# A change to a kernel

A Trainium2 kernel in raw Bass. Each change is traced through the code before it is run; then its result is given, and at the end why.

## The inputs

From the reference program:

~~~python
D_MODEL = 1024
BATCH = 1
SEQ = 128
DEPTH = 2
DEC_BATCH = 1
DEC_SEQ = 256
PAST_LEN = 128
GRID_W = 64
C_CONV = 256
CONV_W = 31
C_FNO = 256
FNO_GROUPS = 4
FNO_GW = C_FNO // FNO_GROUPS
N_HEADS = 8
HEAD_DIM = 64
C_RWKV = N_HEADS * HEAD_DIM
G_RANK = 128
W_RANK = 64
A_RANK = 64
N_DIR = 2
N_BRANCH = 3
D_FF = 2816
N_EXPERTS = 8
TOP_K = 2
D_FF_E = 1408
N_DENSE = (DEPTH + 1) // 2
N_MOE = DEPTH // 2
RMS_EPS = 1e-6
LN_EPS = 1e-5
GN_EPS = 64e-5
OFF_CONV = 0
OFF_FNO = OFF_CONV + 2 * C_CONV
OFF_RWKV = OFF_FNO + C_FNO
N_SHIFT = 3 * C_RWKV + G_RANK + N_DIR * (W_RANK + A_RANK)
OFF_GATE = OFF_RWKV + N_SHIFT
D_IN = OFF_GATE + N_BRANCH * D_MODEL
kernel_name = "hybrid_conv_fnet_rwkv7_diffusion_step"
~~~

The reference program's inputs, by name, type and shape:

~~~text
x_prompt: float32 [1, 128, 1024]
x_sample: float32 [1, 256, 1024]
state_rwkv: float32 [1, 2, 2, 8, 64, 64]
c: float32 [1, 1024]
c_ctx: float32 [1024]
norm1: float32 [2, 1024]
norm2: float32 [2, 1024]
w_ada: float32 [2, 1024, 6144]
b_ada: float32 [2, 6144]
w_in: float32 [2, 1024, 5760]
dw_w: float32 [2, 31, 256]
dw_b: float32 [2, 256]
conv_ln_g: float32 [2, 256]
conv_ln_b: float32 [2, 256]
w_conv_out: float32 [2, 256, 1024]
w_fno_out: float32 [2, 256, 1024]
shift_mu: float32 [2, 1920]
g_up: float32 [2, 128, 512]
dec_w0: float32 [2, 2, 512]
dec_up: float32 [2, 2, 64, 512]
iclr_a0: float32 [2, 2, 512]
iclr_up: float32 [2, 2, 64, 512]
k_k: float32 [2, 512]
k_a: float32 [2, 512]
r_k: float32 [2, 8, 64]
gn_g: float32 [2, 512]
gn_b: float32 [2, 512]
w_rwkv_out: float32 [2, 512, 1024]
w_o: float32 [2, 1024, 1024]
ffn_w_gate: float32 [1, 1024, 2816]
ffn_w_up: float32 [1, 1024, 2816]
ffn_w_down: float32 [1, 2816, 1024]
w_router: float32 [1, 1024, 8]
b_router: float32 [1, 8]
moe_w_gate: float32 [1, 8, 1024, 1408]
moe_w_up: float32 [1, 8, 1024, 1408]
moe_w_down: float32 [1, 8, 1408, 1024]
final_norm: float32 [1024]
~~~

## The kernel

This version passes the check below. Parts that the changes do not touch are left out, as marked.

~~~python
from contextlib import ExitStack
import numpy as np
import concourse.bass as bass
from concourse import mybir
P = 128
DM, DEPTH = 1024, 2
TP, TS = 128, 256
T = TP + TS
SEG = ((0, TP), (TP, T))
KD = DM // P
GRID, CONV_W = 64, 31
CC, CF, CR = 256, 256, 512
HD, NH = 64, 8
NM = CR // P
# ... lines 15 to 28 left out
E_PIECES = [(which, 2 * k, 2, c0, n) for c0, n in CHUNKS for which in ("moe_w_gate", "moe_w_up") for k in range(KD // 2)]
# ... lines 30 to 32 left out
E_RAW, E_PARTS = NPC // 2, 4
# ... lines 34 to 47 left out
def tables():
# ... lines 49 to 55 left out
    out["eps"] = np.tile(np.array([1e-6, 1e-5, 64e-5, 0.0]), (P, 1))
# ... lines 57 to 62 left out
    for name, n in (("p", TP), ("s", TS)):
        t = np.arange(n)
        ang = 2 * np.pi * (np.outer(t, t) % n) / n
        scale = 1.0 / np.sqrt(n * HD)
# ... lines 67 to 85 left out
    at, n = {}, 0
    for k, v in tables().items():
        at[k] = (n, v.shape[1])
# ... lines 89 to 121 left out
        last = transpose(psum[6 + c % 2][:, k * P:(k + 1) * P], eprod[:, (k0 + k) * P:(k0 + k + 1) * P])
# ... lines 123 to 134 left out
def build(nc, dram, outs, marks):
    yp, ys, new_state = outs
    tcol, ncols = table_columns()
    with ExitStack() as ctx:
# ... lines 139 to 141 left out
        psum = [ctx.enter_context(nc.psum_tensor(f"bank{i}", [P, 512], F32)) for i in range(8)]
# ... lines 143 to 152 left out
        xT = cut("xT", o, KD * T).rearrange("p (k t) -> p k t", k=KD); o += KD * T
# ... lines 154 to 164 left out
        hT = cut("hT", o, KD * T).rearrange("p (k t) -> p k t", k=KD); o += KD * T
        low_end = o
        second = cut("second", o, ncols - n_first); o += ncols - n_first
        RING, SLOT = 6, 4 * 256
# ... lines 169 to 194 left out
        sq = cut("sq", o, KD * T).rearrange("p (k t) -> p k t", k=KD)
# ... lines 196 to 209 left out
        rs = cut("rs", o, T); o += 1024
# ... lines 211 to 254 left out
        ident, ones, heads, before, iota = (tab(k) for k in ("ident", "ones", "heads", "before", "iota"))
# ... lines 256 to 259 left out
        eps = {v: tab("eps")[:, i:i + 1] for i, v in enumerate((1e-6, 1e-5, 64e-5))}
# ... lines 261 to 284 left out
        def at(name, *key):
            return sem(name).h, marks.get((name,) + key, 1)
        class Counts:
            def __init__(self, steps):
                self.steps = steps
            def up(self, name, *key, by=1):
                s = sem(name)
                s.n += by
                marks[(name,) + key] = s.n
                if by == 1:
                    self.last = (s.h, s.n)
                return s.h, by
            def step(self):
                return self.up(self.steps)
            def read(self, *job):
                name = f"bank_free{marks.get(('bank',) + job, 0)}"
                self.last = at(name, *job)
                return sem(name).h, 1
            def fill(self, *job):
                return self.up(f"bank_full{marks[('bank',) + job]}", *job)
            def latest(self):
                return self.last
        def bank(*job):
            return psum[marks.get(("bank",) + job, 0)]
        def filled(*job):
            return at(f"bank_full{marks.get(('bank',) + job, 0)}", *job)
        def drained(*job):
            return at(f"bank_free{marks.get(('bank',) + job, 0)}", *job)
# ... lines 313 to 315 left out
        def add(key, src, last):
# ... lines 317 to 377 left out
        def _(sp):
            S = Counts("sync_step")
            for n, (key, (src, k, w), last) in enumerate(blocks):
# ... lines 381 to 387 left out
                if n >= RING:
# ... lines 389 to 391 left out
                    elif prev[0] == "ada":
# ... lines 393 to 395 left out
                dst = ring[n % RING][:, 0:k * w].rearrange("p (k n) -> p k n", k=k)
                sp.dma_start(dst, src).then_inc(*S.up(f"block_in{n % RING}", *key, by=16))
# ... lines 398 to 400 left out
            def expert_weights(e, job):
                for n, (name, k0, kn, c0, w) in enumerate(E_PIECES):
                    if n >= E_RAW and job is None:
                        sp.wait_ge(sem("e_rest").h, n - E_RAW + 1)
                    elif n >= E_RAW:
                        sp.wait_ge(sem("e_rest").h, job * NPC + n - E_RAW + 1)
                    elif job is not None:
                        sp.wait_ge(sem("e_rest").h, (job - 1) * NPC + n - E_RAW + NPC + 1)
                    src = dram[name][0, e].rearrange("(k p) n -> p k n", p=P)[:, k0:k0 + kn, c0:c0 + w]
                    dst = e_raw[n % E_RAW][:, 0:kn * w].rearrange("p (k n) -> p k n", k=kn)
                    sp.dma_start(dst, src).then_inc(sem(e_landed(n)).h, 16)
# ... lines 412 to 421 left out
        def _(pe):
# ... lines 423 to 430 left out
            def begin(*job, use=None):
                b = jobs[0] % 4 if use is None else use
                jobs[0] += use is None
                marks[("bank",) + job] = b
                if b in prev_job:
                    pe.wait_ge(*at(f"bank_free{b}", *prev_job[b]))
                used_for(b, *job)
                return psum[b]
            def transpose(out, src, n=P):
                return pe.transpose(out, src, ident[0:n, 0:n])
            def mm(out, lhsT, rhs, start, stop):
                return pe.matmul(out, lhsT, rhs, start=start, stop=stop)
            def tile(out, w, rhs, kn=KD):
                for k in range(kn):
                    last = mm(out, w(k), rhs(k), k == 0, k == kn - 1)
# ... lines 446 to 448 left out
            def vectors(l):
                b = begin("vec", l)
# ... lines 451 to 453 left out
                last.then_inc(*E.fill("vec", l))
            vectors(0)
            pe.wait_ge(*at("x_in"))
            for k in range(KD):
                b = begin("xt", k)
                for j in range(3):
                    last = transpose(b[:, j * P:(j + 1) * P], xin[:, j, k * P:(k + 1) * P])
                last.then_inc(*E.fill("xt", k))
            for l in range(1, DEPTH):
                pe.wait_ge(*at(f"rows_in{l}"))
# ... lines 464 to 474 stand in the diff
                    key_ = key + (half,)
                    pe.wait_ge(*at(f"block_in{slot_of[key_]}", *key_))
                    slots.append(ring[slot_of[key_]][:, 0:min(kn, 4) * n].rearrange("p (k n) -> p k n", n=n))
                return lambda k, h: slots[k // 4][:, k % 4, h * P:(h + 1) * P]
            def three(out, w, x, i, k, start, stop):
                wr, wl, xr, xl = w[0][:, i], w[1][:, i], x[0][:, k], x[1][:, k]
                mm(out, wr, xr, start, False)
                mm(out, wr, xl, False, False)
                return mm(out, wl, xr, False, stop)
            def dense(job, phase, l, first=False):
                b = begin(*job)
# ... lines 486 to 496 left out
                last.then_inc(*E.fill(*job))
            def ada(l, i):
                if l > 0 and i % 4 == 0:
                    pe.wait_ge(*at("ada_copied", l - 1, i // 4))
                for half in range(2):
# ... lines 502 to 506 left out
                    for k in range(4):
                        for j in range(4):
                            last = mm(psum[4 + i // 4][32 * j:32 * j + 32, (i % 4) * P:(i % 4 + 1) * P],
# ... lines 510 to 513 left out
            def ada_turn(l, groups):
                for g in groups:
                    b = begin("adaT", l, g)
# ... lines 517 to 519 left out
                    last.then_inc(*E.fill("adaT", l, g))
            for l in range(DEPTH):
# ... lines 522 to 527 left out
                parts_left = [(l, i) for i in range(4, 12)] + [(l + 1, i) for i in range(4 if l + 1 < DEPTH else 0)]
                next_ada = (1 for l_, i in parts_left for _ in ada(l_, i))
                def meanwhile(n):
                    for _ in range(n):
                        if next(next_ada, None) is None:
                            for _ in range(FILL):
                                mm(psum[7][:, 0:P], ident, ident, True, True)
# ... lines 535 to 542 left out
                b = begin("kks", l)
                pe.wait_ge(*at("ksq_ready", l))
                some = heads[:, 48:80]
                for m in range(NM):
                    last = mm(b[32 * m:32 * m + 32, 0:T], some, ksq[:, m, :], True, True)
                last.then_inc(*E.fill("kks", l))
                meanwhile(1)
                def lowrank(d):
# ... lines 551 to 554 left out
                    for which in range(2):
                        for m in range(NM):
                            b = begin("low", l, d, which, m)
                            mm(b[:, 0:T], low[r, which, m * P:(m + 1) * P], z[r, 13 + which, :], True, True)\
                                .then_inc(*E.fill("low", l, d, which, m))
                lowrank(0)
                meanwhile(1)
                for m in range(NM):
# ... lines 563 to 566 left out
                    mm(b[:, 0:T], tab("spread")[g, :], ksq[g, 0, :], True, True).then_inc(*E.fill("kkn", l, m))
                for m in range(4, 6):
                    pe.wait_ge(*drained("cf", l, m))
                for j in range(NCP):
# ... lines 571 to 574 left out
                    last.then_inc(*E.fill("fno1", l, j))
                meanwhile(1)
                for j in range(NCP):
                    pe.wait_ge(*drained("fno1", l, j))
                for m in range(2):
# ... lines 580 to 586 left out
                    last.then_inc(*E.fill("fno2", l, m))
                meanwhile(5)
                def conv_norm(w):
# ... lines 590 to 594 left out
                    last.then_inc(*E.fill("cln", l, w))
                for d in range(2):
# ... lines 597 to 602 left out
                    for cp in range(NCP):
                        for i in range(3 if d == 0 else 2):
# ... lines 605 to 608 left out
                            last.then_inc(*E.fill("tok", l, d, cp, i))
                    for cp in range(NCP):
                        for hp in range(NH // 2):
# ... lines 612 to 622 left out
                            last.then_inc(*E.fill("pair", l, d, cp, hp))
# ... lines 624 to 629 left out
                    last.then_inc(*E.fill("s0", l, d))
                    meanwhile(2)
                    quads = [slice(64 * par, 64 * par + 64) for par in range(2)]
                    for lev in range(1, LEVELS + 1):
                        for u in range(NCP + 1):
                            if u < NCP:
# ... lines 636 to 638 left out
                                else:
                                    pe.wait_ge(*drained("D", l, d, lev - 1, u))
# ... lines 641 to 643 left out
                                last.then_inc(*E.fill("X", l, d, lev, u))
                            if u > 0:
# ... lines 646 to 649 left out
                                pe.wait_ge(*drained("X", l, d, lev, w))
# ... lines 651 to 660 left out
                                last.then_inc(*E.fill(*job))
# ... lines 662 to 672 left out
                    for i, step in enumerate(steps(d)):
                        b = bank("W", l, d, i)
                        if i == 0:
                            pe.wait_ge(*drained("s0", l, d))
                        else:
                            for c in steps(d)[i - 1]:
                                if nxt(d, c) != "end":
                                    pe.wait_ge(*drained("S", l, d, c))
# ... lines 681 to 714 left out
                        pe.wait_ge(*drained("U", l, d, i))
                        into_state(0, lambda q, c, h: U[q, u_slot(c), h, :], False)
                        meanwhile(2 if d == 0 else 1)
                    pe.wait_ge(*drained("U", l, d, len(steps(d)) - 1))
                    for cp in range(NCP):
# ... lines 720 to 734 left out
                        last.then_inc(*E.fill("Y", l, d, cp))
                    b = begin("sf", l, d)
                    pe.wait_ge(*drained("S", l, d, 1 - d))
                    for m in range(NM):
                        last = transpose(b[0:64, m * P:(m + 1) * P], Sfin[:, m, :])
                    last.then_inc(*E.fill("sf", l, d))
# ... lines 741 to 743 left out
                def gates(pos, src, kn):
                    b_ = BRANCHES[pos]
                    for m in range(KD):
# ... lines 747 to 750 left out
                        tile(b[:, 0:T], lambda k: wb(k, m % 2), lambda k: src[:, k, :], kn).then_inc(*E.fill("br", l, b_, m))
# ... lines 752 to 754 left out
                for m in range(2):
                    pe.wait_ge(*drained("fno2", l, m))
# ... lines 757 to 759 left out
                for cp in range(NCP):
# ... lines 761 to 765 left out
                    last.then_inc(*E.fill("yt", l, cp))
                for m in range(NM):
# ... lines 768 to 770 left out
                    mm(b[:, 0:T], heads, tmp4[1][:, m * T:(m + 1) * T], True, True).then_inc(*E.fill("bon", l, m))
                for m in range(NM):
                    b = begin("gup", l, m)
                    mm(b[:, 0:T], low[:, 2, m * P:(m + 1) * P], z[:, 12, :], True, True).then_inc(*E.fill("gup", l, m))
                for m in range(NM):
                    pe.wait_ge(*drained("gup", l, m))
# ... lines 777 to 799 left out
            pe.wait_ge(*at("h2_ready", DEPTH - 1))
            pe.wait_ge(*at("h_odd", DEPTH - 1, 1, 3))
# ... lines 802 to 804 left out
            last.then_inc(*E.fill("logit"))
            def turn_tokens(ks):
                for k in ks:
# ... lines 808 to 811 left out
                    last.then_inc(*E.fill("htok", k))
# ... lines 813 to 819 left out
            last.then_inc(*E.fill("logit_turned"))
# ... lines 821 to 829 left out
            last.then_inc(*E.fill("rank"))
# ... lines 831 to 837 left out
            def e_piece(i, n, x, k_out):
# ... lines 839 to 841 left out
                for k in range(kn):
                    for c0 in range(0, w, 512):
# ... lines 844 to 847 left out
                        mm(out, x[1][:, k0 + k, :], wr[:, cols_], False, False)
                        last = mm(out, x[0][:, k0 + k, :], wl[:, cols_], False, stop)
                last.then_inc(s("e_used"), 1)
            def gather(part):
                for k in range(KD):
                    b = psum[2 - 2 * part + k // 4]
                    for j in range(3):
                        last = mm(b[:, (k % 4) * P:(k % 4 + 1) * P], hT_parts[part][:, j, k * P:(k + 1) * P], sel[:, j, :], j == 0, j == 2)
                    if k % 4 == 3:
                        last.then_inc(s("e_gather"), 1)
            def slots(i):
                for j in range(3):
                    transpose(psum[4][:, j * P:(j + 1) * P], sel[:, j, :].bitcast(F32))
                for j in range(3):
                    last = mm(psum[5][:, 0:1], sel[:, j, :].bitcast(F32), wsel[:, j:j + 1], j == 0, j == 2)
                last.then_inc(s("e_selT_full"), 1)
            def scatter(i, n_):
# ... lines 865 to 870 left out
                mm(psum[6 + half][:, :], selT[:, j, :], ey[0][:, cols_], True, False)
                mm(psum[6 + half][:, :], selT[:, j, :], ey[1][:, cols_], False, True).then_inc(s("e_sc"), 1)
# ... lines 873 to 876 left out
            for k in range(6):
                pe.wait_ge(*drained("htok", k))
# ... lines 879 to 881 left out
            with pe.Fori(0, njobs) as i:
                pe.wait_ge(s("e_hG"), i * 4 + 4)
                for c in range(3):
# ... lines 885 to 887 left out
                    for n in range(c * CHUNK_PIECES, (c + 1) * CHUNK_PIECES):
                        which = int(E_PIECES[n][0] == "moe_w_up")
                        e_piece(i, n, hG, lambda k, c0: (psum[2 * (c % 2) + which], k == 0, k == KD - 1))
# ... lines 891 to 896 left out
                for n in range(3 * CHUNK_PIECES, NPC):
# ... lines 898 to 909 left out
                    elif n == GATHER_AT[1]:
                        gather(1)
            for n_ in range(6):
                scatter(njobs, n_)
            for m in range(4):
                prev_job.pop(m, None)
            pe.wait_ge(*at("yacc_ready"))
            for k in range(KD):
                b = begin("ey", k)
                for j in range(3):
# ... lines 920 to 926 stand in the diff
                    for k in range(4):
                        last = transpose(b[:, k * P:(k + 1) * P], sq[:, 4 * half + k, j * P:(j + 1) * P])
                    last.then_inc(*E.fill("yo", j, half))
        @block.scalar
        def _(act):
            E = Counts("act_step")
            a = act.activation
            act.dma_start(first, dram["tables"][:, 0:n_first]).then_inc(*E.up("first_in", by=16))
# ... lines 935 to 946 left out
            for l in range(1, DEPTH):
# ... lines 948 to 955 left out
            def vectors(l):
# ... lines 957 to 960 left out
                ins.then_inc(*E.read("vec", l))
# ... lines 962 to 966 left out
            for k in range(KD):
                act.wait_ge(*filled("xt", k))
                a(xT[:, k, :], bank("xt", k)[:, 0:T], ACT.Copy).then_inc(*E.read("xt", k))
            for l in range(1, DEPTH):
# ... lines 971 to 975 left out
            def squares(l, which):
                for i in range(4):
                    m = 2 * i + 1
                    if which == 1:
                        act.wait_ge(*drained("o", l, m))
                    elif l == DEPTH:
                        act.wait_ge(*drained("ey", m))
                    elif l > 0 and m < 4:
                        act.wait_ge(*at(f"bank_free{m}", "fdown", l - 1, m))
                    elif l > 0:
                        act.wait_ge(*at("fdown_done", l - 1))
                    elif i == 0:
                        act.wait_ge(*E.latest())
# ... lines 989 to 995 stand in the diff
                if n in posted:
                    return
                posted.add(n)
                act.wait_ge(*at(f"block_in{slot_of[block]}", *block))
                if n >= NSLOT:
                    prev, _, _, job = pieces[n - NSLOT]
                    act.wait_ge(*(filled(*job) if job else at("piece_used", *prev)))
# ... lines 1003 to 1009 left out
            allowed = []
            def start_phase(*kinds):
                allowed[:] = kinds
                n = min(i for i, p in enumerate(pieces) if p[0][:2] == kinds[0])
                for i in range(n, n + NSLOT):
                    convert(i)
            def rounded(phase, l, g, src):
# ... lines 1017 to 1023 stand in the diff
                                    bias=mods[:, l, 24 * which + k, s_:s_ + 1], scale=modAs[:, l, which, k, s_:s_ + 1])
                        ins.then_inc(*E.up("h2_ready" if which else "h_ready", l))
                    if which == 0 or l % 2 == 0:
                        act.wait_ge(*E.latest())
                        for g in (2 * i, 2 * i + 1):
                            act.wait_ge(*at("h_odd", l, which, g))
                            rounded("ffn" if which else "z", l, g, hT[:, 2 * g:2 * g + 2, :])
            for l in range(DEPTH):
# ... lines 1032 to 1038 left out
                for m in range(NZ):
                    ahead("z", l, m)
                    act.wait_ge(*filled("z", l, m))
                    a(z[:, m, :], bank("z", l, m)[:, 0:T], ACT.Copy).then_inc(*E.read("z", l, m))
                for m in range(6):
# ... lines 1044 to 1048 left out
                    elif m < 4:
# ... lines 1050 to 1052 left out
                    ins.then_inc(*E.read("cf", l, m))
# ... lines 1054 to 1059 left out
                a(ksq[:, 0, :], bank("kks", l)[:, 0:T], ACT.Sqrt).then_inc(*E.read("kks", l))
                def lowrank(d):
                    if d == 1:
                        act.wait_ge(*filled("Y", l, 0, NCP - 1))
                    for which, name in enumerate(("dec_w0", "iclr_a0")):
                        for m in range(NM):
                            act.wait_ge(*filled("low", l, d, which, m))
                            ins = a(tmp4[which][:, m * T:(m + 1) * T], bank("low", l, d, which, m)[:, 0:T], ACT.Sigmoid,
                                    bias=v(name, l, NM * d + m))
                            ins.then_inc(*E.read("low", l, d, which, m))
                    act.wait_ge(*E.latest())
                    for m in range(NM):
                        ins = a(BK[:, 1, m, :], tmp4[1][:, m * T:(m + 1) * T], ACT.Identity, bias=oneka[:, m:m + 1],
                                scale=v("k_a", l, m))
                    ins.then_inc(*E.up("BK_gain", l, d))
                def exps(d):
# ... lines 1076 to 1078 left out
                    a(pc, tot, ACT.Exp, scale=-DECAY).then_inc(*E.step())
                    a(tmp4[0], tmp4[0], ACT.Exp, scale=-DECAY).then_inc(*E.up("E1_ready", l, d))
                    act.wait_ge(*E.latest())
                    a(tmp4[other(d)], tmp4[L], ACT.Exp, scale=-DECAY).then_inc(*E.up("E2_ready", l, d))
                    act.wait_ge(*E.latest())
                    a(tmp4[L], tmp4[L], ACT.Exp, scale=DECAY).then_inc(*E.up("E3_ready", l, d))
                lowrank(0)
                for j in range(NCP):
                    act.wait_ge(*filled("fno1", l, j))
                    a(fno_z[:, j, :, :], bank("fno1", l, j)[:, :].rearrange("p (m w) -> p m w", m=2), ACT.Copy)\
                        .then_inc(*E.read("fno1", l, j))
                for m in range(2):
                    act.wait_ge(*filled("fno2", l, m))
                    a(fnT[:, m, :], bank("fno2", l, m)[:, 0:T], ACT.Copy).then_inc(*E.read("fno2", l, m))
                exps(0)
                for d in range(2):
# ... lines 1095 to 1098 left out
                    for cp in range(NCP):
                        for i in range(3 if d == 0 else 2):
                            act.wait_ge(*filled("tok", l, d, cp, i))
                            dst = tok[:, i, cp, :] if i < 2 else vtok[:, cp, :]
                            a(dst, bank("tok", l, d, cp, i)[:, :], ACT.Copy).then_inc(*E.read("tok", l, d, cp, i))
# ... lines 1104 to 1108 left out
                    ins.then_inc(*E.read("s0", l, d))
                    for lev in range(1, LEVELS + 1):
                        for u in range(NCP):
# ... lines 1112 to 1115 left out
                            a(Xs[n % 2], bank("X", l, d, lev, u)[:, :], ACT.Copy).then_inc(*E.read("X", l, d, lev, u))
# ... lines 1117 to 1119 left out
                    for i, step in enumerate(steps(d)):
# ... lines 1121 to 1124 left out
                        a(Wb[i % 2][q, :], bank("W", l, d, i)[q, :], ACT.Copy).then_inc(*E.read("W", l, d, i))
                    if d == 0:
                        for cp in range(NCP):
                            act.wait_ge(*filled("Y", l, d, cp))
                            a(Y[:, cp, :], bank("Y", l, d, cp)[:, :], ACT.Copy).then_inc(*E.read("Y", l, d, cp))
# ... lines 1130 to 1133 left out
                    a(so, bank("sf", l, d)[0:64, :], ACT.Copy).then_inc(*E.read("sf", l, d))
# ... lines 1135 to 1142 left out
                for i in range(3 * KD):
# ... lines 1144 to 1148 left out
                    elif i >= 8:
                        act.wait_ge(*drained("br", l, BRANCHES[0], m))
                    a(gsig(i), bank("gate", l, b_, m)[:, 0:T], ACT.Sigmoid).then_inc(*E.read("gate", l, b_, m))
                    if i == 0:
                        act.wait_ge(*drained("cln", l, 0))
# ... lines 1154 to 1157 left out
                    if i == 3:
# ... lines 1159 to 1162 left out
                        a(cq[:, 0, :], bank("cln", l, 1)[:, 0:T], ACT.Sqrt, bias=eps[1e-5], scale=1.0 / CC)\
                            .then_inc(*E.read("cln", l, 1))
# ... lines 1165 to 1167 left out
                    if b_ == 2 and m == 1 and l + 1 < DEPTH:
                        for i in range(NM):
                            act.wait_ge(*drained("gup", l, i))
# ... lines 1171 to 1184 left out
                if l % 2 == 0:
                    for m in range(KF + 1):
                        if m < KF:
                            ahead("fg", l, m)
                            act.wait_ge(*filled("fg", l, m))
                            if m >= 3:
                                act.wait_ge(*drained("fu", l, m - 3))
                            a(fsig[m % 3], bank("fg", l, m)[:, 0:T], ACT.Sigmoid).then_inc(*E.up("fsig_ready", l, m))
                            ahead("fu", l, m)
                        if m > 0:
                            act.wait_ge(*drained("fu", l, m - 1))
# ... lines 1196 to 1208 left out
            for i in range(2):
                a(rt[:, R_P + 3 * i:R_P + 3 * i + 3], rt[:, R_D:R_D + 3], ACT.Sigmoid, scale=1.0 if i == 0 else -1.0)\
# ... lines 1211 to 1213 left out
            def e_round(i, n0, n1):
                for n in range(n0, n1):
# ... lines 1216 to 1219 left out
                    elif n % E_RAW < E_AHEAD:
# ... lines 1221 to 1234 left out
            with act.Fori(0, njobs) as i:
                def e_turn(c):
                    act.wait_ge(s("e_pT_full"), i * 3 + c + 1)
                    src, dst, _ = e_turned(psum, eprodT, c)
                    a(dst, src, ACT.Copy).then_inc(s("e_pT"), 1)
# ... lines 1240 to 1260 left out
                for half in range(2):
                    a(ey[0][:, half * 512:(half + 1) * 512], psum[4 + half][:, :], ACT.Copy, scale=wslot).then_inc(s("e_eyr"), 1)
            squares(DEPTH, 0)
            root(DEPTH, 0)
            for j in range(3):
                for half in range(2):
                    act.wait_ge(*filled("yo", j, half))
                    a(htok[:, j, half * 512:(half + 1) * 512], bank("yo", j, half)[:, :], ACT.Copy)\
                        .then_inc(*E.read("yo", j, half))
                act.wait_ge(*E.latest())
                dst = yp[0] if j == 0 else ys[0][(j - 1) * P:j * P, :]
                act.dma_start(dst, htok[:, j, :]).then_inc(*E.up("out_stored", "y", j, by=16))
        @block.vector
        def _(dve):
            E = Counts("dve_step")
            tt, ts, stt = dve.tensor_tensor, dve.tensor_scalar, dve.scalar_tensor_tensor
            M, A, SUB = ALU.mult, ALU.add, ALU.subtract
            dve.memset(condp, 0.0).then_inc(*E.step())
            dve.wait_ge(*E.latest())
            for i in range(2):
                dve.wait_ge(*at("cond_sig", i))
# ... lines 1282 to 1295 stand in the diff
                            for s_, (t0, t1) in enumerate(SEG):
                                ins = ts(hT[:, k, t0:t1], hT[:, k, t0:t1], modAs[:, l, which, k, s_:s_ + 1],
                                         mods[:, l, 24 * which + k, s_:s_ + 1], M, A)
# ... lines 1299 to 1309 stand in the diff
                    if job(m)[0] == "fdown":
                        dve.wait_ge(*at("piece_used", "fd", l, KF - 1, m // 4))
                    else:
                        dve.wait_ge(*filled(*job(m)))
                    for s_, (t0, t1) in enumerate(SEG):
                        ins = stt(xT[:, m, t0:t1], src[:, t0:t1], mods[:, l, gate + m, s_:s_ + 1], xT[:, m, t0:t1], M, A)
                        if s_ == 0:
                            ins.then_inc(*E.step())
# ... lines 1318 to 1322 left out
                    else:
                        ins.then_inc(*E.read(*job(m)))
# ... lines 1325 to 1337 left out
            def modulation(l, groups):
                ba = v("b_ada", l, 0, 48)
                for g in groups:
# ... lines 1341 to 1346 left out
                    ins.then_inc(*E.read("adaT", l, g))
                dve.wait_ge(*E.latest())
                for which, g, name in ((0, 0, "norm1"), (1, 2, "norm2")):
                    for s_ in range(2 if g in groups else 0):
                        stt(modAs[:, l, which, :, s_], mods[:, l, 24 * which + 8:24 * which + 16, s_], 1.0,
                            v(name, l, 0, 8), A, M).then_inc(*E.up("modA_ready", l, which))
            for l in range(DEPTH):
# ... lines 1354 to 1361 left out
                for g in range(4):
                    rest("z", l, g, hT[:, 2 * g:2 * g + 2, :])
                for g in range(3):
                    full_z = 5 * g + 4
                    dve.wait_ge(*drained('z', l, full_z))
                    for m in range(5 * g, 5 * g + 4):
                        dve.wait_ge(*drained('z', l, m))
# ... lines 1369 to 1378 left out
                    for m in range(5 * g, 5 * g + 5):
                        ins = stt(z[:, m, :], shifted[:, m, :], mix[:, 1, m:m + 1], z[:, m, :], M, A)
# ... lines 1381 to 1388 left out
                for m in range(4):
                    dve.wait_ge(*drained("cf", l, m))
# ... lines 1391 to 1399 left out
                def taps(n):
                    for i in range(done_taps[0], min(done_taps[0] + n, 2 * CONV_W)):
                        j, m = divmod(i, 2)
                        dst = cvT[:, m, :].rearrange("p (r t) -> p r t", t=GRID)
# ... lines 1404 to 1412 left out
                dve.wait_ge(*drained('kks', l))
# ... lines 1414 to 1416 left out
                dve.reciprocal(nrm, nrm).then_inc(*E.up("kkn_ready", l))
                def prep(d):
                    sg, ag, F3 = tmp4[0], tmp4[1], tmp4[3]
                    for m in range(NM):
                        dve.wait_ge(*drained('low', l, d, 0, m))
# ... lines 1422 to 1426 left out
                    if d == 1:
# ... lines 1428 to 1430 left out
                        for m in range(NM):
                            tt(F3.rearrange("p (m c t) -> p m c t", m=NM, c=NC_)[:, m],
                                      F3.rearrange("p (m c t) -> p m c t", m=NM, c=NC_)[:, m],
                                      tot[:, m, :, C - 1:C].broadcast_to([P, NC_, C]), A).then_inc(*E.step())
# ... lines 1435 to 1441 left out
                    if d == 0:
                        for m in range(NM):
                            dve.wait_ge(*filled("kkn", l, m))
                            tt(kk[:, m, :], kk[:, m, :], bank("kkn", l, m)[:, 0:T], M).then_inc(*E.read("kkn", l, m))
                        dve.wait_ge(*E.latest())
                    for m in range(NM):
                        dve.wait_ge(*drained('low', l, d, 1, m))
# ... lines 1449 to 1452 left out
                    for m in range(NM):
                        stt(ar[:, 0, m], kk4[:, m], -1.0, v4(sg)[:, m], M, M).then_inc(*E.step())
# ... lines 1455 to 1464 left out
                for d in range(2):
# ... lines 1466 to 1469 left out
                    for cp in range(NCP):
                        for hp in range(NH // 2):
# ... lines 1472 to 1475 left out
                            tt(S1[:, cp, h0:h0 + 3:2, :], src, msk, M).then_inc(*E.read("pair", l, d, cp, hp))
# ... lines 1477 to 1483 left out
                    for lev in range(1, LEVELS):
                        for u in range(NCP):
                            dve.wait_ge(*filled("D", l, d, lev, u))
                            src = bank("D", l, d, lev, u)[:, :].rearrange("p (h w) -> p h w", h=NH)
                            dve.copy_predicated(inv[:, u, :, :], levels(lev, d), src).then_inc(*E.read("D", l, d, lev, u))
                            dve.wait_ge(*E.latest())
                            dve.transpose(Tt[:, u, :, :], inv[:, u, :, :]).then_inc(*E.up("Tt_ready", l, d, lev, u))
                    for u in range(NCP):
# ... lines 1492 to 1496 left out
                        ins.then_inc(*E.read("QO", l, d, LEVELS, u))
                    for i, step in enumerate(steps(d)):
                        q = slice(64 * (step[0] % 2), 64 * (step[0] % 2) + 64) if len(step) == 1 else slice(0, P)
                        dve.wait_ge(*filled("U", l, d, i))
                        dve.tensor_copy(U[q, u_slot(step[0]), :, :], bank("U", l, d, i)[q, :].rearrange("p (h v) -> p h v", h=NH))\
                            .then_inc(*E.read("U", l, d, i))
                        taps(1)
                        for c in sorted(step, key=lambda c: nxt(d, c) == "end"):
# ... lines 1505 to 1510 left out
                            for hh in range(2):
                                r = slice(64 * hh, 64 * hh + 64)
                                dst = Sfin[r, :, :] if n == "end" else St[r, n, :, r]
# ... lines 1514 to 1536 left out
                def gated(pos, m):
# ... lines 1538 to 1541 left out
                    dst = merged[m] if pos == 0 else g
# ... lines 1543 to 1570 left out
                dve.reciprocal(stat[:, 24:48], stat[:, 24:48]).then_inc(*E.step())
# ... lines 1572 to 1584 left out
                for cp in range(NCP):
# ... lines 1586 to 1591 left out
                    ins.then_inc(*E.read("yt", l, cp))
                for m in range(NM):
                    dve.wait_ge(*filled("bon", l, m))
                    tt(tmp4[2][:, m * T:(m + 1) * T], bank("bon", l, m)[:, 0:T], z[:, 8 + m, :], M).then_inc(*E.read("bon", l, m))
# ... lines 1596 to 1598 left out
                for m in range(NM):
                    dve.wait_ge(*filled("gup", l, m))
                    tt(yT[:, m, :], yT[:, m, :], bank("gup", l, m)[:, 0:T], M).then_inc(*E.read("gup", l, m))
# ... lines 1602 to 1610 left out
                if l % 2 == 0:
                    for g in range(4):
                        rest("ffn", l, g, hT[:, 2 * g:2 * g + 2, :])
                    for m in range(KF):
                        dve.wait_ge(*at("fsig_ready", l, m))
                        dve.wait_ge(*filled("fg", l, m))
                        tt(fsig[m % 3], fsig[m % 3], bank("fg", l, m)[:, 0:T], M).then_inc(*E.read("fg", l, m))
# ... lines 1618 to 1621 left out
                        tt(fprod[m % 3], fsig[m % 3], bank("fu", l, m)[:, 0:T], M).then_inc(*E.read("fu", l, m))
# ... lines 1623 to 1627 left out
            ts(lgT[0:NE, :], bank("logit")[0:NE, 0:T], brt[0:NE, 0:1], None, A).then_inc(*E.read("logit"))
            dve.wait_ge(*filled("logit_turned"))
            lg = rt[:, R_LG:R_LG + 24]
            dve.tensor_copy(lg, bank("logit_turned")[:, 0:24]).then_inc(*E.read("logit_turned"))
# ... lines 1632 to 1663 left out
            stt(rk, bank("rank")[:, 0:24], 1.0, rt[:, 0:24], A, M).then_inc(*E.step())
            cnt = rt[:, R_CNT:R_CNT + 8]
            dve.tensor_copy(cnt, bank("rank")[:, 24:32]).then_inc(*E.read("rank"))
# ... lines 1667 to 1680 left out
            for k in range(6):
                dve.wait_ge(*at("htok_rounded", k))
                hi, lo = (p_.rearrange("p j d -> p (j d)")[:, k * 512:(k + 1) * 512] for p_ in hT_parts)
                tt(lo, bank("htok", k)[:, :], hi.bitcast(F32), SUB).then_inc(*E.read("htok", k))
# ... lines 1685 to 1688 left out
            dve.tensor_tensor_scan(rt[:, R_PS:R_PS + 16], ones[:, 0:16], fl, 0.0, M, A).then_inc(*E.step())
# ... lines 1690 to 1697 left out
            for q in range(8):
                o_ = rt[:, R_TM + 16 * q:R_TM + 16 * q + 16]
                stt(o_, rt[:, R_PS:R_PS + 16], float(q + 1), tab("code")[:, 8:24], ALU.is_equal, M).then_inc(*E.step())
# ... lines 1701 to 1720 left out
            def add_output(i, n_):
                j, half = divmod(n_, 2)
                dve.wait_ge(s("e_sc"), i * 6 + n_ + 1)
                dst = yacc[:, j, half * 512:(half + 1) * 512]
                tt(dst, dst, psum[6 + half][:, :], A).then_inc(s("e_sc_done"), 1)
            def output_rest(i):
                for half in range(2):
                    dve.wait_ge(s("e_eyr"), i * 2 + half + 1)
                    cols_ = slice(half * 512, (half + 1) * 512)
                    stt(ey[1][:, cols_], psum[4 + half][:, :], wslot, ey[0][:, cols_].bitcast(F32), M, SUB).then_inc(s("e_ey"), 1)
# ... lines 1731 to 1734 left out
            with dve.Fori(0, njobs) as i:
                def e_turn_rest(c):
                    dve.wait_ge(s("e_pT"), i * 3 + c + 1)
                    src, rounded_, dst = e_turned(psum, eprodT, c)
                    tt(dst, src, rounded_.bitcast(F32), SUB).then_inc(s("e_pT_rest"), 1)
# ... lines 1740 to 1764 left out
            dve.tensor_copy(stat[:, 84:85], ident[:, 0:1]).then_inc(*E.up("yacc_ready"))
            residual(lambda m: ("ey", m), 1, 40, 2)
            normed(DEPTH, 0, lambda k: v("final_norm", 0, k))
        @block.gpsimd
        def _(pool):
            E = Counts("pool_step")
            def rests(*kinds):
                for n in phase_pieces(*kinds):
                    key, _, raw, _ = pieces[n]
# ... lines 1774 to 1780 stand in the diff
                for d in range(2):
                    pool.wait_ge(*filled("pair", l, d, NCP - 1, NH // 2 - 1))
                    for u in range(NCP):
# ... lines 1784 to 1789 stand in the diff
            for zero in (ey[0], ey[1], selT):
                pool.memset(zero.bitcast(F32), 0.0).then_inc(*E.step())
            pool.memset(wslot, 0.0).then_inc(*E.up("zeroed", "wslot"))
# ... lines 1793 to 1798 stand in the diff
        "ffn_w_gate", "ffn_w_up", "ffn_w_down", "w_router", "b_router",
        "moe_w_gate", "moe_w_up", "moe_w_down", "final_norm"]
_OUTS = [(1, TP, DM), (1, TS, DM), (1, DEPTH, 2, NH, HD, HD)]
def kernel(**inputs):
    import concourse.bacc as bacc
    from concourse.bass_utils import run_bass_kernel_spmd as run
    arrays = {n: np.ascontiguousarray(inputs[n]) for n in _INS}
    arrays["tables"] = np.concatenate(list(tables().values()), 1)
# ... lines 1807 to 1814 left out
~~~

## The check

Each version is built for the chip and then run in the instruction-level simulator with its race detector on. The run must end, and the outputs must be finite and agree with the reference within bounds. A version can fail by a data race, a semaphore race, a deadlock, NaN or inf, wrong values, a read of memory that it has not written, or a refusal by the build. The simulator fills memory that was never written with NaN and refuses most reads of bytes that still belong to an earlier tile.

## Change 1, to the kernel above

~~~diff
--- before.py
+++ after.py
@@ -464,11 +464,20 @@
                 vectors(l)
             def norm_sum(l, which):
                 b = begin("norm", l, which)
-                for k in range(KD):
-                    if k % 2 == 0:
-                        pe.wait_ge(*at("sq_ready", l, which, k // 2))
-                    last = mm(b[:, 0:T], ones, sq[:, k, :], k == 0, k == KD - 1)
+                summands = [0, 2, 4, 6, 7]
+                for k in summands:
+                    if k < 6:
+                        pe.wait_ge(*at("sq_added", l, which, k // 2))
+                    elif k == 6:
+                        pe.wait_ge(*at("sq_ready", l, which, 3))
+                    for j in range(3):
+                        last = mm(b[:, j:j + 1], sq[:, k, j * P:(j + 1) * P], ones[:, 0:1], k + j == 0, k == KD - 1 and j == 2)
                 last.then_inc(*E.fill("norm", l, which))
+                b = begin("norm_row", l, which)
+                pe.wait_ge(*at("rs_ready", l, which))
+                for j in range(3):
+                    last = mm(b[:, j * P:(j + 1) * P], rs[:, j:j + 1].broadcast_to([P, P]), ident, True, True)
+                last.then_inc(*E.fill("norm_row", l, which))
             def weights(key, n, kn=KD):
                 slots = []
                 for half in range((kn + 3) // 4):
@@ -920,7 +929,7 @@
                     last = transpose(b[:, j * P:(j + 1) * P], yacc[:, j, k * P:(k + 1) * P])
                 last.then_inc(*E.fill("ey", k))
             norm_sum(DEPTH, 0)
-            pe.wait_ge(*at("h_ready", DEPTH))
+            pe.wait_ge(*drained("norm_row", DEPTH, 0))
             for j in range(3):
                 for half in range(2):
                     b = begin("yo", j, half)
@@ -989,7 +998,7 @@
                     a(sq[:, 2 * i:2 * i + 2, :], xT[:, 2 * i:2 * i + 2, :], ACT.Square).then_inc(*E.up("sq_ready", l, which, i))
             def root(l, which):
                 act.wait_ge(*filled("norm", l, which))
-                a(rs, bank("norm", l, which)[:, 0:T], ACT.Sqrt, bias=eps[1e-6], scale=1.0 / DM)\
+                a(rs[:, 0:3], bank("norm", l, which)[:, 0:3], ACT.Sqrt, bias=eps[1e-6], scale=1.0 / DM)\
                     .then_inc(*E.read("norm", l, which))
             def convert(n):
                 key, block, raw, _ = pieces[n]
@@ -1017,7 +1026,7 @@
                 a(h_parts[phase][0][:, 2 * g:2 * g + 2, :], src, ACT.Copy).then_inc(*E.up("x_rounded", phase, l, g))
             def modulate(l, which):
                 for i in range(2):
-                    act.wait_ge(*at("xn_ready", l, which, i))
+                    act.wait_ge(*(at("xn_ready", l, which, 0) if i == 0 else drained("norm_row", l, which)))
                     for k in (4 * i, 4 * i + 2):
                         for s_, (t0, t1) in enumerate(SEG):
                             ins = a(hT[:, k, t0:t1], hT[:, k, t0:t1], ACT.Identity,
@@ -1282,14 +1291,14 @@
             tt(condp[:, :, 0:2], cond, condx, M).then_inc(*E.up("cond_ready"))
             def normed(l, which, scale=None):
                 dve.wait_ge(*drained("norm", l, which))
-                dve.reciprocal(rs, rs).then_inc(*E.step())
-                dve.wait_ge(*E.latest())
-                dst = hT if scale is None else sq
+                dve.reciprocal(rs[:, 0:3], rs[:, 0:3]).then_inc(*E.up("rs_ready", l, which))
+                dve.wait_ge(*filled("norm_row", l, which))
+                row = bank("norm_row", l, which)[:, 0:T]
                 if scale is None:
                     for i in range(2):
                         tt(hT[:, 4 * i:4 * i + 4, :], xT[:, 4 * i:4 * i + 4, :],
-                                 rs.rearrange("p (a t) -> p a t", a=1).broadcast_to([P, 4, T]), M)\
-                                     .then_inc(*E.up("xn_ready", l, which, i))
+                                 row.rearrange("p (a t) -> p a t", a=1).broadcast_to([P, 4, T]), M)\
+                                     .then_inc(*(E.up("xn_ready", l, which, 0) if i == 0 else E.read("norm_row", l, which)))
                         dve.wait_ge(*E.latest())
                         for g in (2 * i, 2 * i + 1):
                             k = 2 * g + 1
@@ -1299,11 +1308,11 @@
                             ins.then_inc(*E.up("h_odd", l, which, g))
                 else:
                     for k in range(KD):
-                        ins = stt(sq[:, k, :], xT[:, k, :], scale(k), rs, M, M)
+                        ins = stt(sq[:, k, :], xT[:, k, :], scale(k), row, M, M)
                         if k < KD - 1:
                             ins.then_inc(*E.step())
                         else:
-                            ins.then_inc(*E.up("h_ready", l))
+                            ins.then_inc(*E.read("norm_row", l, which))
             def residual(job, l, gate, which):
                 for m in range(KD):
                     src = bank(*job(m)) if job(m)[0] != "fdown" else psum[m]
@@ -1774,7 +1783,13 @@
                     pool.wait_ge(*at("rounded_ready", *key))
                     wr, wl = w_parts[n % NSLOT]
                     pool.tensor_tensor(wl, raw, wr.bitcast(F32), ALU.subtract).then_inc(*E.up("rest_ready", *key))
+            def add_squares(l, which):
+                for i in range(3):
+                    pool.wait_ge(*at("sq_ready", l, which, i))
+                    pool.tensor_tensor(sq[:, 2 * i, :], sq[:, 2 * i, :], sq[:, 2 * i + 1, :], ALU.add)\
+                        .then_inc(*E.up("sq_added", l, which, i))
             for l in range(DEPTH):
+                add_squares(l, 0)
                 rests(("z", l), ("cf", l))
                 pool.wait_ge(*filled("cf", l, 5))
                 pool.memset(St, 0.0).then_inc(*E.up("St_zero", l))
@@ -1784,6 +1799,7 @@
                         pool.tensor_copy(Tt[:, u, :, :], tab("eye64").rearrange("p (a w) -> p a w", a=1).broadcast_to([P, NH, C]))\
                             .then_inc(*E.up("Tt_eye", l, d, u))
                 rests(("gate", l), ("o", l))
+                add_squares(l, 1)
                 if l % 2 == 0:
                     rests(("fg", l), ("fu", l), ("fd", l))
             pool.wait_ge(*filled("o", DEPTH - 1, KD - 1))
@@ -1793,6 +1809,7 @@
             for k in range(6):
                 pool.wait_ge(*filled("htok", k))
             pool.memset(yacc, 0.0).then_inc(*E.up("zeroed", "yacc"))
+            add_squares(DEPTH, 0)
 _INS = ["x_prompt", "x_sample", "state_rwkv", "c", "c_ctx", "norm1", "norm2", "w_ada", "b_ada", "w_in",
         "dw_w", "dw_b", "conv_ln_g", "conv_ln_b", "w_conv_out", "w_fno_out", "shift_mu", "g_up",
         "dec_w0", "dec_up", "iclr_a0", "iclr_up", "k_k", "k_a", "r_k", "gn_g", "gn_b", "w_rwkv_out", "w_o",
~~~

### Trace

1. The diff, hunk by hunk.
 - PE `norm_sum`: the summands become `[0, 2, 4, 6, 7]`. The operands swap (`sq` stationary, `ones[:, 0:1]` moving) and three columns of the norm bank are written. A new job `norm_row` takes a rotating bank, waits `rs_ready`, and multiplies a broadcast `rs` column by `ident`.
 - PE tail: the wait before `yo` becomes `drained("norm_row", DEPTH, 0)`.
 - ACT `root`: only `rs[:, 0:3]`.
 - ACT `modulate`: for `i == 1` the wait is `drained("norm_row")`.
 - DVE `normed`: reciprocal of three columns, signal `rs_ready`, wait for `norm_row`, read `row` from PSUM. The last increment is `E.read`.
 - Pool: `add_squares`, called at (l,0), (l,1) and (DEPTH,0), adds three pairs in place and raises `sq_added`.

2. Do the summands cover all squares? ACT writes `sq[:, 2 * i:2 * i + 2, :]` for i = 0..3. Pool forms 0+1 in 0, 2+3 in 2, 4+5 in 4. PE sums 0, 2, 4, 6, 7, which is all eight. For k = 0, 2, 4 the wait is `sq_added` 0, 1, 2. For k = 6 it is `sq_ready` 3, whose ACT instruction also wrote 7. Each read has its writer ahead of it.

3. Are the accumulation flags right? Start is `k + j == 0`, true only for k=0, j=0. That matmul has M=128, so it clears the bits of the whole bank in all four quadrants and writes column 0. For k=0, j=1 and j=2 the bits are clear, so they overwrite columns 1 and 2. For k=2, j=0 the bit is set, so it adds. Last trip: k=7, j=2 carries stop and the fill. The PSUM page of the Trainium skill gives exactly this behaviour: first flag only on the first matmul of the bank, groups in disjoint columns. It also says the stop flag has no effect, so on the chip columns 0 and 1 without one are sound. Starting at each j would have lost sums, and the code does not do so.

4. Shapes of the sum: lhsT is `[128 features, 128 tokens]`, rhs `[128, 1]`, out `[128, 1]`, so partition p of column j holds the sum for token 128j+p. ACT reads only `[:, 0:3]`, all written. The bias `eps` is one value per partition and equal on all. The root and reciprocal give 384 values in `rs[:, 0:3]`.

5. Does `norm_row` restore the row? out[m, n] = sum over k of rs[k, j] * ident[k, n] = rs[n, j] for every m. Columns j*128+n for j = 0..2 fill 0:384, which is `row` = `[:, 0:T]` with T = 384, 1536 bytes in one bank. Each matmul has start True and clears the bits of the others' columns, but nothing is accumulated later and data stays. The stationary operand has step 0 in the free dimension and keeps its partitions in dim 0, as required.

6. The chain around `rs`: ACT writes and raises the norm bank's free count. DVE waits `drained("norm")`, does the reciprocal, raises `rs_ready`. PE waits that, reads, fills `norm_row`. DVE waits the fill. Could the next ACT `root` overwrite `rs` during the PE read? The next root waits for the next norm fill, which PE issues after this row's matmuls, with matmuls completing in order. Closed. The removed `dve.wait_ge(*E.latest())` guarded DVE's own read of `rs`; DVE no longer reads it after the reciprocal.

7. Increment counts of the `norm_row` bank. `begin` is called once per job; the DVE side must free once. With scale None, i=0 raises `xn_ready` and i=1 does `E.read`: one. In the other branch only k=7 does `E.read`: one. After i=1, `dve.wait_ge(*E.latest())` waits the bank_free mark that this tt raises, so the following `ts` on `hT` is ordered. After i=0 it waits `xn_ready` 0. ACT for i=1 waits the same bank_free mark, raised after the write of `hT[:, 4:8, :]`. PE cannot give the bank away before that count. Closed.

8. Operand legality: `tt` takes `xT` from SBUF and `row` from PSUM, one PSUM tensor. `stt` takes `xT`, a pointer scalar, and `row`, again one. Pool touches only `sq` in SBUF. Matmul with a one-column fp32 moving operand also stands in `slots`.

9. Can `begin("norm_row")` wait for ever? It waits for the last user of the next rotating bank. At l=0 that is one of the drained `xt` jobs or an adaT job. `normed` uses `modAs` of group 0, so DVE needs that modulation done before. At which=1 the eight `o` jobs precede and `squares` needs them drained through m=7. At l=1, which=0, it is an `fdown` job, drained by `residual` before `normed`. At DEPTH it is an `ey` job, likewise. The order of lines 522 to 527 is left out; nothing printed shows a cycle.

10. Does the rotation shift break a fixed bank? One extra job per norm shifts banks, but readers use `bank(...)` and marks. Four extra jobs precede the expert part, so the shift there is 4 mod 4 = 0. Fixed-bank jobs in the left-out lines cannot be judged.

11. Pool order. `add_squares(l, 0)` comes before `rests(("z", l), ...)`; PE needs the z rests only after the norm, and ACT's squares do not wait for Pool rests of z. Conversions ahead wait on earlier pieces, whose rests Pool has already done. `add_squares(l, 1)` follows the rests of gate and o, which PE's `o` jobs need before squares, and precedes fg, used after the norm. At DEPTH it follows the yacc memset, which the experts need; squares come after `ey`. No cycle. Pool's in-place add reads partitions written by ACT under `sq_ready`, and each core keeps its own sixteen.

12. Reuse of `sq`: the next squares wait for drains of PE jobs issued after this norm, and PE's norm waited `sq_added`, so Pool is behind too. In the final branch DVE writes `sq` after the `norm_row` fill, later than the PE reads. PE `yo` waits the k=7 increment of the in-order DVE queue, at the same instruction as the old `h_ready`.

13. Forecast: no fault is found. The riskiest access is the three-column accumulation in one bank with a single start, closed by `k + j == 0` and the per-bank clearing. Next is ACT's second `modulate` half, closed by `E.read("norm_row", l, which)` on the writing tt. The residual risk lies in left-out aliasing and fixed banks. The version is expected to pass.

Verdict before the run: it passes the check (chance of passing: 82 in 100).

### Result

The version passed the check. It also gave the right result on a Trainium2 chip.

## Why change 1 passed

A near version deadlocked:

~~~text
DeadlockException: Deadlock detected!
simulate(): machine quiescent with 30 timeline(s) still parked — deadlock:
  core 0 I-12324: parked on SemWait { wait: SyncWait { sync_type: semaphore, id: 144, ant_name: Some("bank_free3"), wait_mode: sem_ge_imm, wait_value: Some(142), wait_reg: None }, receive_overhead_ns: 29 }
  core 0 I-14738: parked on SemWait { wait: SyncWait { sync_type: semaphore, id: 109, ant_name: Some("bank_full3"), wait_mode: sem_ge_imm, wait_value: Some(142), wait_reg: None }, receive_overhead_ns: 8 }
[cut]
~~~

From that version to this one:

~~~diff
--- before.py
+++ after.py
@@ -930,5 +930,5 @@
                 last.then_inc(*E.fill("ey", k))
             norm_sum(DEPTH, 0)
-            pe.wait_ge(*at("h_ready", DEPTH))
+            pe.wait_ge(*drained("norm_row", DEPTH, 0))
             for j in range(3):
                 for half in range(2):
@@ -1313,5 +1313,5 @@
                             ins.then_inc(*E.step())
                         else:
-                            ins.then_inc(*E.up("h_ready", l))
+                            ins.then_inc(*E.read("norm_row", l, which))
             def residual(job, l, gate, which):
                 for m in range(KD):
~~~

The weakest place is the final norm. `begin("norm_row", l, which)` takes one of four rotating banks, and the job must be freed exactly once: without its free a later `begin` on that bank waits for ever, and a second free would let a later wait pass too early. In `normed` the branch for `scale is None` frees it with `E.read("norm_row", l, which)` at i = 1. The other branch does so at k = 7 with `ins.then_inc(*E.read("norm_row", l, which))`.

The near version raised `E.up("h_ready", l)` there instead, so the final bank was never freed. Its message shows a wait for `bank_free3` at 142 and another for `bank_full3` at 142. Likely the first is PE in `begin("yo", j, half)` and the second is ACT in `filled("yo", j, half)`. By rotation, norm_row takes the bank after norm's, and the fourth `yo` job, (1, 1), takes norm_row's bank again. PE then waits for a free that never comes, and ACT for the fill behind it. The lines that set the free count are left out, so 142 cannot be recounted.

`pe.wait_ge(*drained("norm_row", DEPTH, 0))` follows the same increment, whose instruction writes the last slice of `sq`, so `yo` still transposes finished data.

The sums hold because start is `k + j == 0`: one clearing of the bank, with the other columns overwriting and then adding, as the PSUM page states.

The trace in hindsight. Step 7 decided it: one free per `norm_row` job in both branches, which is the very count the near version breaks. Step 12 covers the moved `yo` wait and step 3 the single start. Step 9 rests on left-out lines for the bank before `norm_row` at l = 0, and step 10 leaves fixed-bank jobs open. The pass settles both for the simulator, and the right result reported from the chip agrees. Step 10's four extra jobs before the expert part recount correctly: two norms in each of two layers.

To carry over. When a change adds a job on rotating PSUM banks, check that every branch consuming it raises that bank's free semaphore exactly once, including the last use, and follow the rotation to the next job on that bank.
